# A change to a kernel

A Trainium2 kernel in Tile for eight cores. Each change is traced through the code before it is run; then its result is given, and at the end why.

## The inputs

From the reference program:

~~~python
D_MODEL = 1024
BATCH = 1
SEQ = 1024
DEPTH = 1
D_MIX = D_MODEL
SB_HEADS = 8
HEAD_DIM = 64
SB_WIDTH = SB_HEADS * HEAD_DIM
CONV_GROUPS = 8
CONV_WIDTH = D_MIX - SB_WIDTH
CONV_K = 3
SB_BLOCK = 128
N_KEYS = 128
N_EXPERTS = N_KEYS * N_KEYS
PEER_HEADS = 8
PEER_DK = 256
D_HALF = PEER_DK // 2
PEER_TOPK = 16
PEER_CHUNK = 128
EPS = 1e-6
kernel_name = "hymba_sb_conv_peer_block"
_drawn_inputs = setup_float32
def setup_float32(seed: int = 0) -> dict:
    key = jax.random.key(0)
    ks = jax.random.split(key, 14)
    f32 = jnp.float32
    nrm = lambda k, shape, s: jax.random.normal(k, shape, f32) * s
    gain = lambda k, shape: 1.0 + 0.02 * jax.random.normal(k, shape, f32)
    return {
        "x": jax.random.normal(ks[0], (BATCH, SEQ, D_MODEL), f32),
        "mix_norm_g": gain(ks[1], (DEPTH, D_MODEL)),
        "w_in": nrm(ks[2], (DEPTH, D_MODEL, 3 * SB_WIDTH + 3 * CONV_WIDTH), D_MODEL ** -0.5),
        "conv_w": nrm(ks[3], (DEPTH, CONV_K, CONV_WIDTH), 0.5),
        "conv_b": nrm(ks[4], (DEPTH, CONV_WIDTH), 0.02),
        "attn_out_g": gain(ks[5], (DEPTH, SB_WIDTH)),
        "conv_out_g": gain(ks[6], (DEPTH, CONV_WIDTH)),
        "w_out": nrm(ks[7], (DEPTH, D_MIX, D_MODEL), D_MIX ** -0.5),
        "ffn_norm_g": gain(ks[8], (DEPTH, D_MODEL)),
        "peer_wq": nrm(ks[9], (DEPTH, D_MODEL, PEER_HEADS * PEER_DK), D_MODEL ** -0.5),
        "peer_keys": nrm(ks[10], (DEPTH, 2, PEER_HEADS, N_KEYS, D_HALF), D_HALF ** -0.5),
        "peer_u": nrm(ks[11], (DEPTH, N_EXPERTS, D_MODEL), D_MODEL ** -0.5),
        "peer_v": nrm(ks[12], (DEPTH, N_EXPERTS, D_MODEL), 0.5),
        "final_norm_g": gain(ks[13], (D_MODEL,)),
    }
def setup_float32(seed=0):
    import zlib
    import numpy as np
    out = dict(_drawn_inputs(seed))
    spreads = {}
    factors = {}
    for name, (base, spread) in spreads.items():
        noise = np.random.default_rng([zlib.crc32(name.encode()), seed]).standard_normal(out[name].shape)
        drawn = base * np.exp(spread * noise) if base else spread * noise
        out[name] = __import__('jax').numpy.asarray(drawn.astype(out[name].dtype))
    for name, factor in factors.items():
        out[name] = (out[name] * factor).astype(out[name].dtype)
    return out
def setup_inputs():
    return {k: jnp.asarray(v).astype(jnp.bfloat16) for k, v in setup_float32(0).items()}
~~~

## The kernel

This version passes the check below.

~~~python
import concourse.bass as bass
from concourse import mybir
ACT = mybir.ActivationFunctionType
OP = mybir.AluOpType
BF = mybir.dt.bfloat16
F32 = mybir.dt.float32
I32 = mybir.dt.int32
AX = mybir.AxisListType
GROUPS = [list(range(8))]
def input_shard_spec():
    return {
        "peer_u": (None, ("core_a", "core_b", "hbm"), None),
        "peer_v": (None, ("core_a", "core_b", "hbm"), None),
    }
def kernel(tc, ins, outs):
    nc = tc.nc
    x_d = ins["x"][0]
    w_in_d = ins["w_in"][0]
    w_out_d = ins["w_out"][0]
    wq_d = ins["peer_wq"][0]
    keys_d = ins["peer_keys"][0]
    u_d = ins["peer_u"][0]
    v_d = ins["peer_v"][0]
    out_d = outs[0][0]
    pid = nc.sync.partition_id()
    def exchange(out_ap, in_ap, **pat):
        with tc.collective(replica_groups=GROUPS, shared_outs=[out_ap], sems=1) as cc:
            (recv,) = cc.sems
            inc = cc.remote_dma_broadcast_einops(out_ap, in_ap, remote_sem=recv, **pat)
            cc.wait_inc(recv, inc, acquire=[out_ap])
    pers_cm = tc.sbuf_pool(name="pers", bufs=1)
    pers = pers_cm.__enter__()
    ps_cm = tc.psum_pool(name="psum", bufs=1)
    ps = ps_cm.__enter__()
    def mm_tile(shape=(128, 512), dt=F32):
        return ps.tile(list(shape), dt, name="mm", tag="mm", bufs=3)
    def ut_tile(shape=(128, 8, 128), dt=BF):
        return ps.tile(list(shape), dt, name="ut", tag="ut", bufs=2)
    def av_tile(shape=(128, 512), dt=F32):
        return ps.tile(list(shape), dt, name="av", tag="av", bufs=1)
    def w_tile(shape=(128, 512), dt=F32):
        return ps.tile(list(shape), dt, name="wps", tag="wps", bufs=2)
    def after(inst, target):
        tc.add_manual_dep(inst.ins, target.ins.name, mybir.DependencyInfo(mybir.DependencyClass.Sync, mybir.DependencyReason.DATA), reason="order")
    ut_cm = tc.sbuf_pool(name="utp", bufs=1, side="right")
    utp = ut_cm.__enter__()
    wsrc = pers.tile([128, 512], BF, name="wsrc")
    nc.vector.memset(wsrc[:], 0.0)
    negones = pers.tile([128, 128], BF, name="negones")
    nc.vector.memset(negones[:], -1.0)
    df = pers.tile([128, 128], F32, name="df")
    di = ii = pers.tile([128, 128], I32, name="ii")
    nc.gpsimd.iota(di[:], [[1, 128]], base=0, channel_multiplier=-1)
    nc.vector.tensor_copy(df[:], di[:])
    ident = pers.tile([128, 128], BF, name="ident")
    nc.vector.tensor_single_scalar(ident[:], df[:], 0.0, op=OP.is_equal)
    mhalf = pers.tile([128, 1], F32, name="mhalf")
    nc.vector.memset(mhalf[:], -0.5)
    nc.gpsimd.iota(ii[:], [[1, 128]], base=0, channel_multiplier=0)
    cmask = pers.tile([128, 128], BF, name="cmask")
    negL = pers.tile([128, 128], BF, name="negL")
    half2 = pers.tile([128, 2], BF, name="half2")
    pair = pers.tile([128, 128], F32, name="pair")
    identf = pers.tile([128, 128], F32, name="identf")
    iot = pers.tile([128, 128, 16], BF, name="iot")
    sel = pers.tile([128, 4, 64], BF, name="sel")
    def consts_attention():
        nc.vector.tensor_single_scalar(cmask[:], df[:], 0.0, op=OP.is_gt)
        nc.vector.tensor_scalar(negL[:], df[:], 0.0, -1.0, op0=OP.is_le, op1=OP.mult)
        nc.vector.memset(half2[:], 0.0)
        nc.vector.memset(half2[0:64, 0:1], 1.0)
        nc.vector.memset(half2[64:128, 1:2], 1.0)
    def consts_late(tmp):
        iob = tmp.tile([128, 128], BF, name="iob")
        nc.vector.tensor_copy(iob[:], ii[:])
        nc.vector.tensor_copy(iot[:], iob[:].unsqueeze(2).to_broadcast([128, 128, 16]))
        pmi = tmp.tile([128, 64], I32, name="pmi")
        nc.gpsimd.iota(pmi[:], [[0, 64]], base=0, channel_multiplier=1)
        nc.vector.tensor_single_scalar(pmi[:], pmi[:], 15, op=OP.bitwise_and)
        pmf = tmp.tile([128, 64], F32, name="pmf")
        nc.vector.tensor_copy(pmf[:], pmi[:])
        iof = tmp.tile([128, 64], F32, name="iof")
        nc.vector.tensor_copy(iof[:], ii[:, 0:64])
        nc.vector.tensor_tensor(out=pmf[:], in0=iof[:], in1=pmf[:], op=OP.subtract)
        for pp in range(4):
            nc.vector.tensor_single_scalar(sel[:, pp, :], pmf[:], 16.0 * pp, op=OP.is_equal)
    UT = utp.tile([128, 16, 8, 128], BF, name="UT")
    xn_all = [utp.tile([128, 8, 8, 64], BF, name=f"xn_all{h}") for h in range(2)]
    xnT = [pers.tile([128, 8, 64], BF, name=f"xnT{h}") for h in range(2)]
    x1 = [pers.tile([128, 512], F32, name=f"x1_{h}") for h in range(2)]
    keysT = pers.tile([128, 16, 128], BF, name="keysT")
    fg = pers.tile([128, 512], BF, name="fg")
    gT = pers.tile([128, 24], F32, name="gT")
    cT = pers.tile([128, 4], F32, name="cT")
    def rstd(ms, scale, rows):
        t = pers.tile([128, ms.shape[1]], F32, name="rs_t", tag="rs_t", bufs=4)
        r = pers.tile([128, ms.shape[1]], F32, name="rs_r", tag="rs_r", bufs=4)
        nc.vector.tensor_scalar(t[:rows], ms, scale, 1e-6, op0=OP.mult, op1=OP.add)
        nc.gpsimd.tensor_tensor(out=r[:rows], in0=t[:rows], in1=mhalf[:rows].to_broadcast([rows, ms.shape[1]]), op=OP.pow)
        return r
    mid_cm = tc.sbuf_pool(name="mid", bufs=1)
    mid = mid_cm.__enter__()
    wq = mid.tile([128, 8, 2048], BF, name="wq", offset=0)
    wout = mid.tile([128, 8, 1024], BF, name="wout", offset=32768)
    us_cm = tc.sbuf_pool(name="ustp", bufs=1, side="right", reuse_waits="tile")
    us = us_cm.__enter__()
    fc_cm = tc.sbuf_pool(name="frontC", bufs=1)
    fc = fc_cm.__enter__()
    fa_cm = tc.sbuf_pool(name="frontA", bufs=1)
    fa = fa_cm.__enter__()
    graw = fc.tile([24, 128], BF, name="graw")
    nc.scalar.dma_start(out=graw[0:8, :], in_=ins["mix_norm_g"][0].rearrange("(r f) -> r f", r=8))
    nc.scalar.dma_start(out=graw[8:16, :], in_=ins["ffn_norm_g"][0].rearrange("(r f) -> r f", r=8))
    nc.scalar.dma_start(out=graw[16:24, 0:64], in_=ins["attn_out_g"][0].rearrange("(r f) -> r f", r=8))
    nc.scalar.dma_start(out=graw[16:24, 64:128], in_=ins["conv_out_g"][0].rearrange("(r f) -> r f", r=8))
    craw = fc.tile([4, 128], BF, name="craw")
    nc.gpsimd.memset(craw[:], 0.0)
    xt = []
    def load_x(n):
        t = mid.tile([128, 1024], BF, name=f"xt{n}", offset=2048 * n)
        nc.sync.dma_start(out=t[:], in_=x_d[n * 128:(n + 1) * 128, :])
        xt.append(t)
    wS = fa.tile([128, 8, 3, 2, 64], BF, name="wS")
    w_in_v = w_in_d.rearrange("(c p) (s f) -> p c s f", p=128, s=6)
    def load_w(s):
        nc.sync.dma_start(out=wS[:, :, s % 3, s // 3, :], in_=w_in_v[:, :, s, bass.ds(pid * 64, 64)])
    load_x(0)
    load_x(1)
    load_w(0)
    load_w(3)
    load_x(2)
    load_x(3)
    for s in (1, 4, 2, 5):
        load_w(s)
    nc.sync.dma_start(out=craw[0:3, 64:128], in_=ins["conv_w"][0][:, bass.ds(pid * 64, 64)])
    nc.sync.dma_start(out=craw[3:4, 64:128], in_=ins["conv_b"][:, bass.ds(pid * 64, 64)])
    for n in range(4, 8):
        load_x(n)
    selr = fa.tile([8, 4, 128], BF, name="selr")
    u_v = u_d.rearrange("(j e) d -> j e d", e=128)
    ust = []
    def load_u(j):
        t = us.tile([128, 1024], BF, name="ust", tag="ust", bufs=12)
        nc.sync.dma_start(out=t[:], in_=u_v[j])
        ust.append(t)
    x_own = []
    for h in range(2):
        t = fc.tile([128, 512], BF, name=f"xown{h}")
        for dh in range(2):
            nc.sync.dma_start(out=t[64 * dh:64 * dh + 64, :], in_=x_d[bass.ds(pid * 64 + 512 * h, 64), dh * 512:(dh + 1) * 512])
        x_own.append(t)
    for r0 in (0, 4):
        for part in range(2):
            nc.sync.dma_start(out=wout[64 * part:64 * part + 64, r0:r0 + 4], in_=w_out_d[512 * part + 64 * r0:512 * part + 64 * r0 + 256, :].rearrange("(r p) d -> p r d", p=64))
    for j in range(12):
        load_u(j)
    kraw = us.tile([128, 16, 128], BF, name="kraw")
    wq_v = wq_d.rearrange("(c p) n -> p c n", p=128)
    def load_wq(c, target):
        after(nc.sync.dma_start(out=wq[:, c, :], in_=wq_v[:, c, :]), target)
    def load_rest():
        for j in range(12, 16):
            load_u(j)
        for two in range(2):
            nc.sync.dma_start(out=kraw[:, two::2, :], in_=keys_d[two].rearrange("h n d -> n h d"))
        for dh in range(2):
            nc.sync.dma_start(out=fg[64 * dh:64 * dh + 64, :], in_=ins["final_norm_g"][dh * 512:(dh + 1) * 512].unsqueeze(0).to_broadcast([64, 512]))
    def ut_group(j, eng="v"):
        tp = ut_tile()
        for c in range(8):
            nc.tensor.transpose(tp[:, c, :], ust[j][:, c * 128:(c + 1) * 128], ident[:])
        if eng == "a":
            nc.scalar.copy(UT[:, j], tp[:])
        else:
            nc.vector.tensor_copy(UT[:, j], tp[:])
    def keys_group(q):
        tp = ut_tile()
        for k in range(8):
            nc.tensor.transpose(tp[:, k, :], kraw[:, q * 8 + k, :], ident[:])
        nc.vector.tensor_copy(keysT[:, q * 8:(q + 1) * 8, :], tp[:])
    ms_cm = tc.manual_schedule(engines={mybir.EngineType.PE, mybir.EngineType.DVE, mybir.EngineType.Activation})
    ms_cm.__enter__()
    def warm(n):
        wt = av_tile()
        for k in range(n):
            nc.tensor.matmul(wt[:], lhsT=negones[:], rhs=wsrc[:], start=True, stop=True)
    def gains():
        gps = ut_tile([128, 24])
        nc.tensor.transpose(gps[:], graw[:], ident[0:24, 0:24])
        nc.vector.tensor_copy(gT[:], gps[:])
    def conv_gains():
        gps = ut_tile([128, 4])
        nc.tensor.transpose(gps[:], craw[:], ident[0:4, 0:4])
        nc.vector.tensor_copy(cT[:], gps[:])
    g_mix, g_ffn, g_out = gT[:, 0:8], gT[:, 8:16], gT[:, 16:24]
    def scale_w(g):
        for c in range(8):
            w = wS[:, c, g]
            if c >= 5:
                nc.scalar.activation(w, w, ACT.Copy, scale=g_mix[:, c:c + 1])
            else:
                nc.vector.tensor_scalar(w, w, g_mix[:, c:c + 1], None, op0=OP.mult)
    xT = mid.tile([128, 8, 1024], BF, name="xT", offset=16384)
    pj = [fc.tile([128, 1024], BF, name=f"pj{g}") for g in range(3)]
    ssq = [fa.tile([128, 4], F32, name=f"ss{th}") for th in range(2)]
    rb = [fa.tile([128, 512], F32, name=f"rb{th}") for th in range(2)]
    def xtr(n, eng="v"):
        tp = ut_tile()
        for c in range(8):
            nc.tensor.transpose(tp[:, c, :], xt[n][:, c * 128:(c + 1) * 128], ident[:])
        (nc.scalar.copy if eng == "a" else nc.vector.tensor_copy)(xT[:, :, n * 128:(n + 1) * 128], tp[:])
    def sqx(n, eng="a"):
        acc = ssq[n // 4][:, n % 4:n % 4 + 1]
        if eng == "a":
            junk = fa.tile([128, 1024], BF, name="junk", tag="junk", bufs=1)
            nc.scalar.activation(junk[:], xt[n][:], ACT.Square, accum_out=acc)
        else:
            junkv = fa.tile([128, 1024], BF, name="junkv", tag="junkv", bufs=1)
            nc.vector.tensor_tensor_reduce(out=junkv[:], in0=xt[n][:], in1=xt[n][:], scale=1.0, scalar=0.0, op0=OP.mult, op1=OP.add, accum_out=acc)
    rrow = {}
    def rows_a(th):
        rrow[th] = rstd(ssq[th][:], 1.0 / 1024, 128)
    def rows_b(th):
        r = rrow[th]
        rhl = fa.tile([128, 8], BF, name="rhl", tag="rhl", bufs=2)
        nc.vector.tensor_copy(rhl[:, 0:4], r[:])
        nc.vector.tensor_tensor(out=rhl[:, 4:8], in0=r[:], in1=rhl[:, 0:4], op=OP.subtract)
        rTp = ut_tile([8, 128])
        nc.tensor.transpose(rTp[:], rhl[:], ident[:])
        rTs = fa.tile([8, 128], BF, name="rTs", tag="rTs", bufs=2)
        nc.vector.tensor_copy(rTs[:], rTp[:])
        rrow[th] = rTs
    def rows_c(th):
        rbp = w_tile()
        for k in range(4):
            nc.tensor.matmul(rbp[:, k * 128:(k + 1) * 128], lhsT=selr[:, k, :], rhs=rrow[th][:], start=True, stop=True)
        nc.scalar.copy(rb[th][:], rbp[:])
    pps = {}
    def proj_mm(th, g, hooks={}):
        sl = slice(th * 512, (th + 1) * 512)
        p = pps[th, g] = mm_tile()
        for c in range(8):
            if c in hooks:
                hooks[c](th)
            nc.tensor.matmul(p[:], lhsT=wS[:, c, g].rearrange("p a b -> p (a b)"), rhs=xT[:, c, sl], start=(c == 0), stop=(c == 7))
    def proj_ev(th, g):
        sl = slice(th * 512, (th + 1) * 512)
        p = pps[th, g]
        if g == 0:
            nc.vector.scalar_tensor_tensor(qz[0:64, sl], p[0:64], 0.125, rb[th][0:64], op0=OP.mult, op1=OP.mult)
            nc.vector.tensor_tensor(out=pj[0][64:128, sl], in0=p[64:128], in1=rb[th][64:128], op=OP.mult)
        else:
            nc.vector.tensor_tensor(out=pj[g][:, sl], in0=p[:], in1=rb[th][:], op=OP.mult)
    qz = fc.tile([128, 1024], BF, name="qz")
    nc.gpsimd.memset(qz[64:128, :], 0.0)
    vt = fc.tile([128, 8, 2, 64], BF, name="vt")
    def vtr(th):
        vps = ut_tile([128, 4, 64])
        for k in range(4):
            n = 4 * th + k
            nc.tensor.transpose(vps[:, k, :], pj[2][0:64, n * 128:(n + 1) * 128], ident[0:64, 0:64])
        nc.scalar.copy(vt[:, 4 * th:4 * th + 4], vps[:].unsqueeze(2).to_broadcast([128, 4, 2, 64]))
    consts_attention()
    nc.vector.tensor_single_scalar(identf[:], df[:], 0.0, op=OP.is_equal)
    nc.vector.tensor_copy(pair[:], identf[:])
    for po in (0, 64):
        nc.vector.tensor_copy(pair[po:po + 64, 64 - po:128 - po], identf[po:po + 64, po:po + 64])
    seltmp = fa.tile([8, 4], F32, name="seltmp")
    nc.vector.tensor_tensor(out=seltmp[:], in0=identf[0:8, 0:4], in1=identf[0:8, 4:8], op=OP.add)
    nc.vector.tensor_copy(selr[:], seltmp[:].unsqueeze(2).to_broadcast([8, 4, 128]))
    warm(8)
    xtr(0)
    sqx(0)
    xtr(1)
    sqx(1)
    gains()
    scale_w(0)
    xtr(2)
    sqx(2)
    xtr(3)
    sqx(3)
    rows_a(0)
    scale_w(1)
    proj_mm(0, 0)
    proj_mm(0, 1, {4: rows_b, 6: rows_c})
    proj_ev(0, 0)
    proj_ev(0, 1)
    xtr(4, "a")
    xtr(5, "a")
    scale_w(2)
    fb_cm = tc.sbuf_pool(name="frontB", bufs=1)
    fb = fb_cm.__enter__()
    send = fb.tile([128, 1024], BF, name="send")
    hi = slice(64, 128)
    u = fb.tile([128, 1026], BF, name="u")
    nc.vector.memset(u[hi, 0:2], 0.0)
    dg = fb.tile([128, 3, 128], BF, name="dg")
    def conv_taps():
        conv_gains()
        for k in range(3):
            nc.vector.tensor_scalar(dg[hi, k, :], ident[hi, :], cT[hi, k:k + 1], None, op0=OP.mult)
    def conv_u(h):
        a, b = 512 * h, 512 * h + 512
        nc.vector.tensor_tensor(out=u[hi, a + 2:b + 2], in0=pj[1][hi, a:b], in1=pj[2][hi, a:b], op=OP.mult)
    def conv_y(h):
        a, b = 512 * h, 512 * h + 512
        yp = w_tile()
        for k in range(3):
            nc.tensor.matmul(yp[:], lhsT=dg[hi, k, :], rhs=u[hi, a + k:b + k], start=(k == 0), stop=(k == 2))
        nc.vector.scalar_tensor_tensor(send[hi, a:b], yp[hi], cT[hi, 3:4], pj[0][hi, a:b], op0=OP.add, op1=OP.mult)
    kT = pj[1]
    sp, S = {}, {}
    def zs(h):
        nj = 4 * h + 4
        for j in reversed(range(nj)):
            c0 = max(0, 128 * j - 512 * h)
            zp = mm_tile()
            nc.tensor.matmul(zp[:, c0:512], lhsT=kT[:, j * 128:(j + 1) * 128], rhs=qz[:, 512 * h + c0:512 * h + 512], start=True, stop=True)
            s_ = fb.tile([128, 512], BF, name="sp", tag="sp", bufs=8)
            nc.scalar.activation(s_[:, c0:512], zp[:, c0:512], ACT.Softplus)
            diag = j >= 4 * h
            if diag:
                nc.vector.tensor_tensor(out=s_[:, c0:c0 + 128], in0=s_[:, c0:c0 + 128], in1=cmask[:], op=OP.mult)
            sp[h, j] = (s_, c0, diag)
            if j == nj - 1:
                S[h, j - 1] = s_
            elif j > 0:
                prev = S[h, j]
                nxt = fb.tile([128, 512], BF, name="S", tag="S", bufs=6)
                e0 = c0
                if diag:
                    e0 = c0 + 128
                    nc.vector.tensor_copy(nxt[:, c0:e0], s_[:, c0:e0])
                if e0 < 512:
                    nc.vector.tensor_tensor(out=nxt[:, e0:512], in0=prev[:, e0:512], in1=s_[:, e0:512], op=OP.add)
                S[h, j - 1] = nxt
    ats = {}
    def logits(h, j):
        s_, c0, diag = sp[h, j]
        lp = mm_tile()
        nc.tensor.matmul(lp[:, c0:512], lhsT=kT[:, j * 128:(j + 1) * 128], rhs=qz[:, 512 * h + c0:512 * h + 512], start=True, stop=False)
        if j < 4 * h + 3:
            c1 = sp[h, j + 1][1]
            nc.tensor.matmul(lp[:, c1:512], lhsT=negones[:], rhs=S[h, j][:, c1:512], start=False, stop=False)
        nc.tensor.matmul(lp[:, c0:512], lhsT=negL[:], rhs=s_[:, c0:512], start=False, stop=True)
        at = fb.tile([128, 512], BF, name="at", tag="at", bufs=3)
        nc.scalar.activation(at[:, c0:512], lp[:, c0:512], ACT.Exp)
        if diag:
            nc.vector.tensor_tensor(out=at[:, c0:c0 + 128], in0=at[:, c0:c0 + 128], in1=cmask[:], op=OP.min)
        ats[h, j] = at
    avp = {}
    def av(h, j):
        s_, c0, diag = sp[h, j]
        if j == 4 * h + 3:
            avp[h] = av_tile()
            nc.tensor.matmul(avp[h][:], lhsT=negones[:], rhs=wsrc[:], start=True, stop=False)
        nc.tensor.matmul(avp[h][:, c0:512], lhsT=vt[:, j].rearrange("p a b -> p (a b)"), rhs=ats[h, j][:, c0:512], start=False, stop=(j == 0))
    rvs = []
    def exch_o(h):
        nc.vector.tensor_copy(send[0:64, h * 512:(h + 1) * 512], avp[h][0:64])
        rv = fb.tile([128, 8, 64], BF, name="rv", tag="rv", bufs=1)
        exchange(rv[:], send[:, h * 512:(h + 1) * 512], rearrange="R p (S t) -> S p R t")
        rvs.append(rv)
    sqi = []
    def oproj(h):
        rv = rvs[h]
        rg = fb.tile([128, 8, 64], BF, name="rg", tag="rg", bufs=1)
        nc.vector.tensor_tensor(out=rg[:], in0=rv[:], in1=g_out.unsqueeze(2).to_broadcast([128, 8, 64]), op=OP.mult)
        sq = fb.tile([128, 8, 64], BF, name="sq", tag="sq", bufs=1)
        sqi.append(nc.vector.tensor_tensor(out=sq[:], in0=rv[:], in1=rv[:], op=OP.mult))
        sps = ut_tile([128, 2], F32)
        wps = [w_tile() for _ in range(2)]
        for r in range(8):
            for part in range(2):
                rows_ = slice(64 * part, 64 * part + 64)
                for dh in range(2):
                    nc.tensor.matmul(wps[part][64 * dh:64 * dh + 64, :], lhsT=rg[rows_, r, :], rhs=wout[rows_, r, dh * 512:(dh + 1) * 512], start=(r == 0), stop=(r == 7))
            if r == 1:
                for dh in range(2):
                    for r2_ in range(8):
                        nc.tensor.matmul(sps[64 * dh:64 * dh + 64], lhsT=sq[:, r2_, :], rhs=half2[:], start=(r2_ == 0), stop=(r2_ == 7))
        rr = rstd(sps[:], 1.0 / 512, 128)
        acc = x1[h]
        nc.vector.scalar_tensor_tensor(acc[:], wps[0][:], rr[:, 0:1], x_own[h][:], op0=OP.mult, op1=OP.add)
        nc.vector.scalar_tensor_tensor(acc[:], wps[1][:], rr[:, 1:2], acc[:], op0=OP.mult, op1=OP.add)
    xnf = [fb.tile([128, 512], F32, name="xnf", tag="xnf", bufs=1) for h in range(2)]
    def fnorm(h):
        acc = x1[h]
        junk2 = fb.tile([128, 512], BF, name="junk2", tag="junk2", bufs=1)
        ss2 = fb.tile([128, 1], F32, name="ss2", tag="ss2", bufs=2)
        nc.scalar.activation(junk2[:], acc[:], ACT.Square, accum_out=ss2[:])
        sp2 = ut_tile([128, 1], F32)
        nc.tensor.matmul(sp2[:], lhsT=pair[:], rhs=ss2[:], start=True, stop=True)
        r2 = rstd(sp2[:], 1.0 / 1024, 128)
        nc.vector.tensor_scalar(xnf[h][:], acc[:], r2[:, 0:1], None, op0=OP.mult)
    def xntr(h):
        tp = ut_tile([128, 4, 128], F32)
        for k in range(4):
            nc.tensor.transpose(tp[:, k, :], xnf[h][:, k * 128:(k + 1) * 128], identf[:])
        nc.vector.tensor_tensor(out=xnT[h][:].rearrange("p (dh k) t -> p k dh t", dh=2), in0=tp[:].rearrange("p k (dh t) -> p k dh t", dh=2), in1=g_ffn.rearrange("p (dh k) -> p k dh", dh=2).unsqueeze(3).to_broadcast([128, 4, 2, 64]), op=OP.mult)
        exchange(xn_all[h][:], xnT[h][:], repeat="R p c i -> S p R c i")
    zs(0)
    proj_mm(0, 2)
    conv_taps()
    proj_ev(0, 2)
    conv_u(0)
    logits(0, 3)
    logits(0, 2)
    vtr(0)
    logits(0, 1)
    logits(0, 0)
    conv_y(0)
    xtr(6)
    av(0, 3)
    av(0, 2)
    xtr(7)
    av(0, 1)
    av(0, 0)
    exch_o(0)
    for n in range(4, 8):
        sqx(n)
    rows_a(1)
    proj_mm(1, 0)
    proj_mm(1, 1)
    oproj(0)
    for c in range(4):
        load_wq(c, sqi[0])
    load_rest()
    proj_mm(1, 2, {2: rows_b, 5: rows_c})
    proj_ev(1, 0)
    proj_ev(1, 1)
    proj_ev(1, 2)
    ut_group(0)
    zs(1)
    conv_u(1)
    fnorm(0)
    ut_group(1)
    vtr(1)
    ut_group(2)
    conv_y(1)
    xntr(0)
    ut_group(3)
    ut_group(4)
    logits(1, 7)
    logits(1, 6)
    ut_group(5)
    logits(1, 5)
    av(1, 7)
    av(1, 6)
    ut_group(6)
    logits(1, 4)
    av(1, 5)
    ut_group(7)
    logits(1, 3)
    av(1, 4)
    ut_group(8)
    logits(1, 2)
    av(1, 3)
    ut_group(9)
    logits(1, 1)
    av(1, 2)
    ut_group(10)
    logits(1, 0)
    av(1, 1)
    ut_group(11)
    av(1, 0)
    exch_o(1)
    for j in range(12, 16):
        ut_group(j, "va"[j % 2])
    keys_group(0)
    keys_group(1)
    us_cm.__exit__(None, None, None)
    gp_cm = tc.sbuf_pool(name="gp", bufs=1, side="right", reuse_waits="tile")
    gp = gp_cm.__enter__()
    G = gp.tile([128, 16, 8, 128], BF, name="G")
    def up(h, j):
        p = mm_tile()
        for c in range(8):
            nc.tensor.matmul(p[:], lhsT=UT[:, j, c, :], rhs=xn_all[h][:, :, c, :], start=(c == 0), stop=(c == 7))
        nc.scalar.activation(G[:, j, 4 * h:4 * h + 4, :].rearrange("p q (r a) -> p r q a", r=8), p[:].rearrange("p (r q a) -> p r q a", r=8, q=4), ACT.Gelu_apprx_tanh)
    up(0, 0)
    oproj(1)
    for c in range(4, 8):
        load_wq(c, sqi[1])
    up(0, 1)
    fnorm(1)
    up(0, 2)
    xntr(1)
    consts_late(fa)
    up(0, 3)
    up(0, 4)
    fb_cm.__exit__(None, None, None)
    fa_cm.__exit__(None, None, None)
    fc_cm.__exit__(None, None, None)
    gq_cm = tc.sbuf_pool(name="gq", bufs=1, side="right", reuse_waits="tile")
    gq = gq_cm.__enter__()
    qTt = gq.tile([128, 16, 128], BF, name="qTt")
    sc = gq.tile([128, 16, 128], F32, name="sc")
    sci = sc[:].bitcast(I32)
    def qproj(g):
        p = w_tile([128, 4, 128])
        for k in range(4):
            hc = g * 4 + k
            for h in range(2):
                for c in range(8):
                    nc.tensor.matmul(p[:, k, h * 64:(h + 1) * 64], lhsT=wq[:, c, hc * 128:(hc + 1) * 128], rhs=xnT[h][:, c, :], start=(c == 0), stop=(c == 7))
        nc.vector.tensor_copy(qTt[:, g * 4:(g + 1) * 4, :], p[:])
    def scores(g):
        p = ut_tile([128, 4, 128], F32)
        for k in range(4):
            hc = g * 4 + k
            nc.tensor.matmul(p[:, k, :], lhsT=qTt[:, hc, :], rhs=keysT[:, hc, :], start=True, stop=True)
        nc.vector.scalar_tensor_tensor(sci[:, g * 4:(g + 1) * 4, :], p[:].bitcast(I32), -128, ii[:].unsqueeze(1).to_broadcast([128, 4, 128]), op0=OP.bitwise_and, op1=OP.bitwise_or)
    qproj(0)
    for g in range(1, 4):
        qproj(g)
        scores(g - 1)
    up(0, 5)
    scores(3)
    ms_cm.__exit__(None, None, None)
    mid_cm.__exit__(None, None, None)
    late_cm = tc.sbuf_pool(name="late", bufs=1, reuse_waits="tile")
    late = late_cm.__enter__()
    V = late.tile([128, 16, 1024], BF, name="V")
    v_v = v_d.rearrange("(j e) d -> e j d", e=128)
    for j in range(0, 16, 4):
        nc.sync.dma_start(out=V[:, j:j + 4, :], in_=v_v[:, j:j + 4, :])
    wrt = [late.tile([128, 8, 16, 32], BF, name="wr", tag="wr", bufs=2) for _ in range(4)]
    rt_cm = tc.sbuf_pool(name="routing", bufs=1, reuse_waits="tile")
    rtp_ = rt_cm.__enter__()
    ws = [rtp_.tile([128, 128, 32], BF, name="ws", tag="ws", bufs=2) for _ in range(4)]
    vals = rtp_.tile([128, 16, 16], F32, name="vals")
    for hc in range(16):
        nc.vector.max(out=vals[:, hc, 0:8], in_=sc[:, hc, :])
        nc.vector.match_replace(out=sc[:, hc, :], in_to_replace=vals[:, hc, 0:8], in_values=sc[:, hc, :], imm_value=-3.0e38)
        nc.vector.max(out=vals[:, hc, 8:16], in_=sc[:, hc, :])
    vv = vals[:].rearrange("p (h two) k -> p h two k", two=2)
    vi = rtp_.tile([128, 16, 16], I32, name="vi")
    nc.vector.tensor_single_scalar(vi[:], vals[:].bitcast(I32), 127, op=OP.bitwise_and)
    viv = vi[:].rearrange("p (h two) k -> p h two k", two=2)
    i1s = rtp_.tile([128, 8, 16], I32, name="i1s")
    nc.vector.tensor_single_scalar(i1s[:], viv[:, :, 0, :], 7, op=OP.logical_shift_left)
    cand = rtp_.tile([128, 8, 16, 16], F32, name="cand")
    ci2 = sc[:].rearrange("p x n -> p (x n)").bitcast(I32)
    ci4 = ci2.rearrange("p (h a b) -> p h a b", h=8, a=16)
    off = rtp_.tile([128, 16], F32, name="off")
    nc.vector.tensor_copy(off[:], vals[:, :, 3])
    vo = rtp_.tile([128, 16, 16], F32, name="vo")
    nc.vector.tensor_tensor(out=vo[:], in0=vals[:], in1=off[:].unsqueeze(2).to_broadcast([128, 16, 16]), op=OP.subtract)
    vov = vo[:].rearrange("p (h two) k -> p h two k", two=2)
    nc.vector.tensor_single_scalar(vov[:, :, 0, :], vov[:, :, 0, :], 1.0 / 64, op=OP.add)
    B4 = [128, 8, 16, 16]
    nc.vector.tensor_tensor(out=cand[:], in0=vov[:, :, 0, :].unsqueeze(3).to_broadcast(B4), in1=vov[:, :, 1, :].unsqueeze(2).to_broadcast(B4), op=OP.add)
    nc.vector.tensor_tensor(out=ci4, in0=i1s[:].unsqueeze(3).to_broadcast(B4), in1=viv[:, :, 1, :].unsqueeze(2).to_broadcast(B4), op=OP.bitwise_or)
    cf = cand[:].rearrange("p h a b -> p (h a b)").bitcast(I32)
    nc.vector.scalar_tensor_tensor(cf, cf, -16384, ci2, op0=OP.bitwise_and, op1=OP.bitwise_or)
    best = rtp_.tile([128, 8, 16], F32, name="best")
    for hh in range(8):
        cv = cand[:, hh].rearrange("p a b -> p (a b)")
        nc.vector.max(out=best[:, hh, 0:8], in_=cv)
        nc.vector.match_replace(out=cv, in_to_replace=best[:, hh, 0:8], in_values=cv, imm_value=-3.0e38)
        nc.vector.max(out=best[:, hh, 8:16], in_=cv)
    bi = best[:].bitcast(I32)
    r1i = rtp_.tile([128, 128], I32, name="r1i")
    r2i = rtp_.tile([128, 128], I32, name="r2i")
    bif = bi.rearrange("p h k -> p (h k)")
    nc.vector.tensor_scalar(r1i[:], bif, 7, 127, op0=OP.logical_shift_right, op1=OP.bitwise_and)
    nc.vector.tensor_single_scalar(r2i[:], bif, 127, op=OP.bitwise_and)
    rt = rtp_.tile([128, 3, 128], BF, name="rt")
    nc.vector.tensor_copy(rt[:, 0, :], r1i[:])
    nc.vector.tensor_copy(rt[:, 1, :], r2i[:])
    ex = rtp_.tile([128, 8, 16], F32, name="ex")
    nc.vector.tensor_tensor(out=ex[:], in0=best[:], in1=best[:, :, 0:1].to_broadcast([128, 8, 16]), op=OP.subtract)
    th_ = rtp_.tile([128, 8, 16], F32, name="th_")
    nc.scalar.activation(th_[:], ex[:], ACT.Tanh, scale=0.5)
    nc.vector.tensor_scalar(ex[:], th_[:], -1.0, 1.0, op0=OP.mult, op1=OP.add)
    nc.vector.reciprocal(ex[:], ex[:])
    nc.vector.scalar_tensor_tensor(ex[:], th_[:], 1.0, ex[:], op0=OP.add, op1=OP.mult)
    sm = rtp_.tile([128, 8], F32, name="sm")
    nc.vector.tensor_reduce(out=sm[:], in_=ex[:], axis=AX.X, op=OP.add)
    nc.vector.reciprocal(sm[:], sm[:])
    nc.vector.tensor_tensor(out=rt[:, 2, :].rearrange("p (h k) -> p h k", h=8), in0=ex[:], in1=sm[:].unsqueeze(2).to_broadcast([128, 8, 16]), op=OP.mult)
    rtp = ut_tile([128, 3, 128])
    for k in range(3):
        nc.tensor.transpose(rtp[:, k, :], rt[:, k, :], ident[:])
    rT = rtp_.tile([128, 3, 128], BF, name="rT")
    nc.vector.tensor_copy(rT[:], rtp[:])
    wr = []
    for q in range(4):
        for t16 in range(2):
            o2 = rtp_.tile([128, 128, 16], BF, name="o2", tag="o2", bufs=2)
            o1 = rtp_.tile([128, 128, 16], BF, name="o1", tag="o1", bufs=2)
            tsl = slice(q * 32 + t16 * 16, q * 32 + t16 * 16 + 16)
            col = lambda k: rT[:, k, tsl].unsqueeze(1).to_broadcast([128, 128, 16])
            nc.vector.tensor_tensor(out=o2[:], in0=iot[:], in1=col(1), op=OP.is_equal)
            nc.vector.tensor_tensor(out=o1[:], in0=iot[:], in1=col(0), op=OP.is_equal)
            nc.vector.tensor_tensor(out=o1[:], in0=o1[:], in1=col(2), op=OP.mult)
            for t4 in range(4):
                wp = w_tile([128, 4, 128])
                for k in range(4):
                    nc.tensor.matmul(wp[:, k, :], lhsT=o2[:, :, t4 * 4 + k], rhs=o1[:, :, t4 * 4 + k], start=True, stop=True)
                tb = t16 * 16 + t4 * 4
                nc.scalar.copy(ws[q][:, :, tb:tb + 4].rearrange("p i t -> p t i"), wp[:])
        wrq = wrt[q]
        exchange(wrq[:].rearrange("p r j t -> p r (j t)"), ws[q][:].rearrange("p (s j) t -> p s (j t)", s=8), rearrange="R p S x -> S p R x")
        wr.append(wrq)
    rt_cm.__exit__(None, None, None)
    for h in range(2):
        for j in range(16):
            if h or j > 5:
                up(h, j)
    tail_cm = tc.sbuf_pool(name="tail", bufs=1, reuse_waits="tile")
    tail = tail_cm.__enter__()
    for h in range(2):
        F = av_tile()
        for pp in range(4):
            pc = h * 4 + pp
            q, o = pc // 2, (pc % 2) * 16
            g3 = G[:, :, pc, :].rearrange("p j (r a) -> p j r a", r=8)
            nc.vector.tensor_tensor(out=g3, in0=g3, in1=wr[q][:, :, :, o:o + 16].rearrange("p r j a -> p j r a"), op=OP.mult)
            pb = tail.tile([128, 1024], BF, name="pb", tag="pb", bufs=2)
            for dh in range(2):
                dp = mm_tile()
                for j in range(16):
                    nc.tensor.matmul(dp[:], lhsT=G[:, j, pc, :], rhs=V[:, j, dh * 512:(dh + 1) * 512], start=(j == 0), stop=(j == 15))
                if dh == 0:
                    nc.scalar.copy(pb[:, 0:512], dp[:])
                else:
                    nc.vector.tensor_copy(pb[:, 512:1024], dp[:])
            rp = tail.tile([128, 1024], BF, name="rp", tag="rp", bufs=2)
            exchange(rp[:], pb[:], rearrange="R (S a) d -> S (R a) d")
            for dh in range(2):
                nc.tensor.matmul(F[64 * dh:64 * dh + 64, :], lhsT=sel[:, pp, :], rhs=rp[:, dh * 512:(dh + 1) * 512], start=(pp == 0), stop=(pp == 3))
        nc.vector.tensor_tensor(out=x1[h][:], in0=F[:], in1=x1[h][:], op=OP.add)
        junk3 = tail.tile([128, 512], BF, name="junk3", tag="junk3", bufs=2)
        ss3 = tail.tile([128, 1], F32, name="ss3", tag="ss3", bufs=2)
        nc.scalar.activation(junk3[:], x1[h][:], ACT.Square, accum_out=ss3[:])
        sp3 = ut_tile([128, 1], F32)
        nc.tensor.matmul(sp3[:], lhsT=pair[:], rhs=ss3[:], start=True, stop=True)
        r3 = rstd(sp3[:], 1.0 / 1024, 128)
        ob = tail.tile([128, 512], BF, name="ob", tag="ob", bufs=2)
        nc.vector.scalar_tensor_tensor(ob[:], x1[h][:], r3[:, 0:1], fg[:], op0=OP.mult, op1=OP.mult)
        og = tail.tile([128, 8, 512], BF, name="og", tag="og", bufs=2)
        exchange(og[:], ob[:], repeat="R p d -> S p R d")
        for dh in range(2):
            nc.sync.dma_start(out=out_d[h * 512:(h + 1) * 512, dh * 512:(dh + 1) * 512].rearrange("(r i) d -> i r d", r=8), in_=og[64 * dh:64 * dh + 64])
    tail_cm.__exit__(None, None, None)
    late_cm.__exit__(None, None, None)
    gq_cm.__exit__(None, None, None)
    gp_cm.__exit__(None, None, None)
    ut_cm.__exit__(None, None, None)
    ps_cm.__exit__(None, None, None)
    pers_cm.__exit__(None, None, None)
~~~

## The check

Each version is built for the chip and then run in the instruction-level simulator with its race detector on. The run must end, and the outputs must be finite and agree with the reference within bounds. A version can fail by a data race, a semaphore race, a deadlock, NaN or inf, wrong values, a read of memory that it has not written, or a refusal by the build. The simulator fills memory that was never written with NaN and refuses most reads of bytes that still belong to an earlier tile. Tile gives a tile its slot at its first write; tiles of one tag take their slots in the order in which the code first writes them, while other ready work may be reordered; a deadlock over slots is found when the kernel is built.

## Change 1, to the kernel above

~~~diff
--- before.py
+++ after.py
@@ -100,7 +100,7 @@
         return r
     mid_cm = tc.sbuf_pool(name="mid", bufs=1)
     mid = mid_cm.__enter__()
-    wq = mid.tile([128, 8, 2048], BF, name="wq", offset=0)
+    wq = [mid.tile([128, 4, 2048], BF, name=f"wq{k}", offset=16384 * k) for k in range(2)]
     wout = mid.tile([128, 8, 1024], BF, name="wout", offset=32768)
     us_cm = tc.sbuf_pool(name="ustp", bufs=1, side="right", reuse_waits="tile")
     us = us_cm.__enter__()
@@ -157,7 +157,7 @@
     kraw = us.tile([128, 16, 128], BF, name="kraw")
     wq_v = wq_d.rearrange("(c p) n -> p c n", p=128)
     def load_wq(c, target):
-        after(nc.sync.dma_start(out=wq[:, c, :], in_=wq_v[:, c, :]), target)
+        after(nc.sync.dma_start(out=wq[c // 4][:, c % 4, :], in_=wq_v[:, c, :]), target)
     def load_rest():
         for j in range(12, 16):
             load_u(j)
@@ -281,13 +281,6 @@
     sqx(3)
     rows_a(0)
     scale_w(1)
-    proj_mm(0, 0)
-    proj_mm(0, 1, {4: rows_b, 6: rows_c})
-    proj_ev(0, 0)
-    proj_ev(0, 1)
-    xtr(4, "a")
-    xtr(5, "a")
-    scale_w(2)
     fb_cm = tc.sbuf_pool(name="frontB", bufs=1)
     fb = fb_cm.__enter__()
     send = fb.tile([128, 1024], BF, name="send")
@@ -310,10 +303,12 @@
         nc.vector.scalar_tensor_tensor(send[hi, a:b], yp[hi], cT[hi, 3:4], pj[0][hi, a:b], op0=OP.add, op1=OP.mult)
     kT = pj[1]
     sp, S = {}, {}
-    def zs(h):
+    def zs(h, fill={}):
         nj = 4 * h + 4
         for j in reversed(range(nj)):
             c0 = max(0, 128 * j - 512 * h)
+            if j in fill:
+                ut_group(fill[j])
             zp = mm_tile()
             nc.tensor.matmul(zp[:, c0:512], lhsT=kT[:, j * 128:(j + 1) * 128], rhs=qz[:, 512 * h + c0:512 * h + 512], start=True, stop=True)
             s_ = fb.tile([128, 512], BF, name="sp", tag="sp", bufs=8)
@@ -399,74 +394,83 @@
             nc.tensor.transpose(tp[:, k, :], xnf[h][:, k * 128:(k + 1) * 128], identf[:])
         nc.vector.tensor_tensor(out=xnT[h][:].rearrange("p (dh k) t -> p k dh t", dh=2), in0=tp[:].rearrange("p k (dh t) -> p k dh t", dh=2), in1=g_ffn.rearrange("p (dh k) -> p k dh", dh=2).unsqueeze(3).to_broadcast([128, 4, 2, 64]), op=OP.mult)
         exchange(xn_all[h][:], xnT[h][:], repeat="R p c i -> S p R c i")
+    proj_mm(0, 0)
+    def rows_b0(th):
+        rows_b(th)
+        scale_w(2)
+    proj_mm(0, 1, {4: rows_b0, 6: rows_c, 7: lambda th: conv_taps()})
+    proj_ev(0, 0)
+    proj_ev(0, 1)
+    xtr(4)
+    xtr(5)
     zs(0)
+    logits(0, 3)
+    logits(0, 2)
     proj_mm(0, 2)
-    conv_taps()
     proj_ev(0, 2)
     conv_u(0)
-    logits(0, 3)
-    logits(0, 2)
-    vtr(0)
     logits(0, 1)
     logits(0, 0)
+    vtr(0)
+    xtr(6)
     conv_y(0)
-    xtr(6)
     av(0, 3)
     av(0, 2)
-    xtr(7)
     av(0, 1)
     av(0, 0)
     exch_o(0)
+    xtr(7)
     for n in range(4, 8):
         sqx(n)
     rows_a(1)
     proj_mm(1, 0)
     proj_mm(1, 1)
+    rows_b(1)
+    ut_group(0)
+    rows_c(1)
+    proj_ev(1, 0)
     oproj(0)
     for c in range(4):
         load_wq(c, sqi[0])
     load_rest()
-    proj_mm(1, 2, {2: rows_b, 5: rows_c})
-    proj_ev(1, 0)
+    proj_mm(1, 2)
     proj_ev(1, 1)
+    ut_group(1)
+    fnorm(0)
+    ut_group(2)
+    zs(1, {6: 3, 4: 4, 2: 5})
     proj_ev(1, 2)
-    ut_group(0)
-    zs(1)
+    xntr(0)
     conv_u(1)
-    fnorm(0)
-    ut_group(1)
     vtr(1)
-    ut_group(2)
+    ut_group(6)
     conv_y(1)
-    xntr(0)
-    ut_group(3)
-    ut_group(4)
     logits(1, 7)
     logits(1, 6)
-    ut_group(5)
+    ut_group(7)
     logits(1, 5)
     av(1, 7)
     av(1, 6)
-    ut_group(6)
+    ut_group(8)
     logits(1, 4)
     av(1, 5)
-    ut_group(7)
+    ut_group(9)
     logits(1, 3)
     av(1, 4)
-    ut_group(8)
+    ut_group(10)
     logits(1, 2)
     av(1, 3)
-    ut_group(9)
+    ut_group(11)
     logits(1, 1)
     av(1, 2)
-    ut_group(10)
+    ut_group(12)
     logits(1, 0)
     av(1, 1)
-    ut_group(11)
+    ut_group(13)
     av(1, 0)
     exch_o(1)
-    for j in range(12, 16):
-        ut_group(j, "va"[j % 2])
+    ut_group(14)
+    ut_group(15, "a")
     keys_group(0)
     keys_group(1)
     us_cm.__exit__(None, None, None)
@@ -503,7 +507,7 @@
             hc = g * 4 + k
             for h in range(2):
                 for c in range(8):
-                    nc.tensor.matmul(p[:, k, h * 64:(h + 1) * 64], lhsT=wq[:, c, hc * 128:(hc + 1) * 128], rhs=xnT[h][:, c, :], start=(c == 0), stop=(c == 7))
+                    nc.tensor.matmul(p[:, k, h * 64:(h + 1) * 64], lhsT=wq[c // 4][:, c % 4, hc * 128:(hc + 1) * 128], rhs=xnT[h][:, c, :], start=(c == 0), stop=(c == 7))
         nc.vector.tensor_copy(qTt[:, g * 4:(g + 1) * 4, :], p[:])
     def scores(g):
         p = ut_tile([128, 4, 128], F32)
~~~

### Trace

1. The diff, hunk by hunk.
 - `wq` becomes two tiles of [128, 4, 2048] bf16 at offsets 0 and 16384 of `mid`. `load_wq` and `qproj` index them as `c // 4`, `c % 4`.
 - The first `proj_mm(0, *)` block moves below the definitions, so `fb` opens earlier. `scale_w(2)` and `conv_taps` become hooks inside `proj_mm(0, 1)`. `xtr(4)` and `xtr(5)` now evacuate on VectorE.
 - `zs` gains `fill`, which calls `ut_group` (tag `ut`).
 - First half: `logits(0, 3)` and `logits(0, 2)` move before `proj_mm(0, 2)`, `vtr(0)` moves after `logits(0, 0)`, and `xtr(7)` moves after `exch_o(0)`.
 - Second half: `rows_b(1)` and `rows_c(1)` leave the hooks, the `ut_group` calls spread out, and `proj_ev(1, 2)` goes after `zs(1)`.

2. `wq` bytes. Each half is 4·2048·2 = 16384 bytes. Half 0 spans 0..16384, exactly `xt0`..`xt7` (8 × 2048). Half 1 spans 16384..32768, exactly `xT` (8·1024·2). `wout` begins at 32768. Is an old reader still due when a half is first written? `load_wq(0)` follows `xtr(7)` and `sqx(4..7)` in the code, the last readers of `xt`. `load_wq(4)` follows `oproj(1)`, long after `proj_mm(1, 2)`, the last reader of `xT`. The reads `wq[c // 4][:, c % 4, ...]` for c = 0, 3, 4, 7 name (0,0), (0,3), (1,0), (1,3), the rows that `load_wq` writes. The names and ranges agree.

3. Hooks of `proj_mm(0, 1)`. At c = 4, `rows_b` transposes into a `ut` bank while the `mm` accumulation stays open in another bank, and `scale_w(2)` then writes `wS[:, c, 2]`. The remaining matmuls read group 1. At c = 6, `rows_c` fills `rb[0]` before `proj_ev(0, 0)` reads it. At c = 7, `conv_taps` reads `craw`, loaded by earlier DMAs, and writes `cT` and `dg`, both before `conv_y`. Group 2 is scaled before `proj_mm(0, 2)`. Every dependence here points to an earlier line, so this hunk has no cycle.

4. `fb` opening before `rhl` and `rTs` are taken from `fa`: is that a new pattern? `consts_late(fa)` already takes new `fa` tiles while `fb` is open, and that code is unchanged. The added late tiles are small (2 × 16 and 2 × 256 bytes per partition).

5. `zs(0)`. It takes four `sp` tiles of 8 and two `S` tiles of 6. Its `mm` tiles are each released by a Softplus. `kT` and `qz` for columns 0..511 come from `proj_ev(0, 1)` and `proj_ev(0, 0)`, and the zero rows of `qz` from the gpsimd memset. This part is sound.

6. First-half `at` slots. `at` is taken with `tag="at", bufs=3`, and `logits` runs four times before any `av`. Under the `manual_schedule` block, which names PE, DVE and Activation, those engines keep the code's order. The Exp writes are:
 - `logits(0, 3)`: slot 1
 - `logits(0, 2)`: slot 2
 - `logits(0, 1)`: slot 3
 - `logits(0, 0)`: no slot is free until one of the first three tiles has been read by its `av`.

 The first such reader on PE is `av(0, 3)`, through `rhs=ats[h, j][:, c0:512]`. So the fourth Exp waits for the matmul of `av(0, 3)`.

7. What does `av(0, 3)` wait for? Its stationary operand is `vt[:, j]` with j = 3. Those bytes are written only by `vtr(0)`, through `nc.scalar.copy(vt[:, 4 * th:4 * th + 4], ...)`, an instruction on ScalarE. Before the change `vtr(0)` stood between `logits(0, 2)` and `logits(0, 1)`, so that copy preceded the fourth Exp. Now the calls run `logits(0, 1)`, `logits(0, 0)`, `vtr(0)`, which places the copy behind the fourth Exp in the Activation order. The Trainium skill's PSUM page states that the ScalarE queue is strict FIFO, so the copy cannot pass a waiting Exp once queued.

8. The loop, closed: Exp of `logits(0, 0)` → slot of an `at` tile → matmul of `av(0, 3)` → `vt[:, 3]` → ScalarE copy of `vtr(0)` → behind that same Exp. Could another release break it? The first three `at` tiles are read by `av(0, 3)`, `av(0, 2)` and `av(0, 1)`. All three read `vt` rows written by the same copy, so any choice of slot gives the same circle. Could the diagonal's `OP.min` release a tile? It writes the tile in place, and the `av` reader still follows. Could `xtr(6)` or `conv_y` help? They use `ut`, `wps` and VectorE, and release no `at` slot. `bufs=3` is untouched by the diff. The circle holds on every schedule that keeps Activation in code order.

9. Remaining places, briefly. `pps[1, 2]` keeps one `mm` slot through `zs(1)`, since its reader `proj_ev(1, 2)` follows. With slots taken from a free pool the other two serve the eight `zp` tiles; under strict rotation the third `zp` would wait on a later DVE line. The printed lines do not settle which, so no verdict rests on it. In the second half `vtr(1)` precedes every `logits(1, *)`, and at most three `at` tiles are live there, so that half does not repeat the circle. `ust[12]` and `ust[13]` need `ut_group(0)` and `ut_group(1)`, which come earlier than `ut_group(12)` and `ut_group(13)`.

10. Weighing. The only certain fault is the slot circle of steps 6 to 8, and it does not depend on timing. No data value is reached before it, because a deadlock over slots is found when the kernel is built. The forecast is that the build's slot allocation finds that the fourth `at` tile can never get its slot, and reports a deadlock.

Verdict before the run: it deadlocks (chance of passing: 4 in 100).

### Result

The version deadlocked.

~~~text
concourse.bass_interp.DeadlockException: Deadlock detected!
Tile at_462 (needed by I-463, InstActivation from kernel.py::342) is waiting for a slot of tag 'at' (without tag= or offset=, a tile's tag is its name) of pool 'frontB' (bufs=3); all of that tag's slots are held by at_430, at_437, at_455.
Tile ust_629 (needed by I-630, InstDMACopy from kernel.py::144) is waiting for a slot of tag 'ust' (without tag= or offset=, a tile's tag is its name) of pool 'ustp' (bufs=12); all of that tag's slots are held by ust_194, ust_196, ust_198, ust_200, ust_202, ust_204, ust_206, ust_208, ust_210, ust_212, ust_214, ust_216.
If the tiles on a line above must be live at the same time, raise bufs= for their tag or give some of them another tag.
Core 0, ins I-464, InstTensorTensor from kernel.py::344 deadlocked waiting for instruction I-463, InstActivation from kernel.py::342 to complete in instruction I-464
Core 0, ins I-470, InstTensorCopy from kernel.py::262 deadlocked waiting for instruction I-463, InstActivation from kernel.py::342 to start in instruction I-470
Core 0, ins I-480, InstTensorCopy from kernel.py::211 deadlocked waiting for instruction I-464, InstTensorTensor from kernel.py::344 to start in instruction I-480
Core 0, ins I-485, InstTensorScalarPtr from kernel.py::303 deadlocked waiting for instruction I-480, InstTensorCopy from kernel.py::211 to start in instruction I-485
Core 0, ins I-488, InstMatmult from kernel.py::352 deadlocked waiting for instruction I-470, InstTensorCopy from kernel.py::262 to complete in instruction I-488
Core 0, ins I-489, InstMatmult from kernel.py::352 deadlocked waiting for instruction I-470, InstTensorCopy from kernel.py::262 to complete in instruction I-489
Core 0, ins I-489, InstMatmult from kernel.py::352 deadlocked waiting for instruction I-488, InstMatmult from kernel.py::352 to start in instruction I-489
[cut]
~~~

## Trying a fix

Steps 6 to 8 found this. `at_462` is the fourth tile, held out by `at_430`, `at_437`, `at_455`; I-463 is its Exp, I-470 the copy of `vtr(0)`, I-488 the waiting `av` matmul. `ust_629` likely only follows. With `bufs=3` kept, the copy must precede I-463; moving `vtr(0)` needs no extra SBUF.

~~~diff
--- before.py
+++ after.py
@@ -411,6 +411,6 @@
     conv_u(0)
     logits(0, 1)
+    vtr(0)
     logits(0, 0)
-    vtr(0)
     xtr(6)
     conv_y(0)
~~~

The copy of `vtr(0)` now precedes the fourth Exp, so `av(0, 3)` can run and free a slot. Before it, PE needs one `ut` slot for `xtr(6)` and one `wps` slot for `conv_y(0)`, both free. No byte is added. The risk is the second half: `pps[1, 2]` holds one of three `mm` slots across `zs(1)`, which works if slots come from a free pool, and the late `ust` loads follow `ut_group(0)`. Chance of passing: 85 in 100.

The patched version passed the check.

The run confirms that placing `vtr(0)` before `logits(0, 0)` cures the circle for the check, with `bufs=3` kept. It gives up one part of the change, the place of `vtr(0)` behind all four first-half `logits`. The `ust` message went without a patch of its own, so it was a consequence. The second half needed no mending. The patched version was not run on a chip.

## Why change 1 failed

An `at` slot comes free only after the `av` matmul that reads its tile, so nothing else that matmul reads may wait, through data, slots or engine order, for the write that needs the slot. `manual_schedule` keeps Activation in code order, which makes the place of the `vt` copy decisive. In the passing kernel `vtr(0)` stood before `logits(0, 1)`, so the copy preceded the fourth Exp.

On a chip. The build stops while the instructions are being ordered, so no program exists and nothing reaches a chip.

The trace in hindsight. The forecast was right, and steps 6 to 8 decided it. Step 7's added support, strict FIFO of the ScalarE queue, was not what stopped the build; the code order kept by `manual_schedule`, on which steps 6 and 8 rest, was. The doubt left open in step 9, whether the `mm` slot held through `zs(1)` blocks, is settled by the patched version: it keeps `proj_ev(1, 2)` after `zs(1)` and passes.

To carry over. When calls are reordered under a manual schedule, count the tiles of each tag written before the first reader that frees one, and where they outnumber `bufs`, check that neither that reader nor the producer of any of its other operands waits for the write that needs the slot. Where the manual schedule names that write's engine, an operand produced on it must come ahead of the write in the code; one produced on another engine may come later, as long as nothing there waits for that write.
